# A change to a kernel

A Trainium2 kernel in raw Bass for eight cores. Each change is traced through the code before it is run; then its result is given, and at the end why.

## The inputs

From the reference program:

~~~python
D_MODEL = 1024
BATCH = 4
SEQ = 4096
DEPTH = 1
MEM_LEN = 256
POOL_WINDOWS = (2, 4, 8, 16)
POOL_GROUPS = 4
POOL_GROUP_DIM = D_MODEL // 8
POOL_WIDTH = POOL_GROUPS * POOL_GROUP_DIM
RET_HEADS = 4
RET_QK_DIM = D_MODEL // 8
RET_V_DIM = D_MODEL // 4
RET_QK_WIDTH = RET_HEADS * RET_QK_DIM
RET_V_WIDTH = RET_HEADS * RET_V_DIM
RET_CHUNK = 128
ROPE_BASE = 10000.0
XA_HEADS = 4
XA_HEAD_DIM = D_MODEL // 8
XA_WIDTH = XA_HEADS * XA_HEAD_DIM
N_BRANCHES = 3
IN_WIDTHS = (POOL_WIDTH, RET_QK_WIDTH, RET_QK_WIDTH, RET_V_WIDTH, RET_V_WIDTH, XA_WIDTH, N_BRANCHES * D_MODEL)
N_GROUPS = 4
EXPERTS_PER_GROUP = 8
TOP_K = 2
D_EXPERT = D_MODEL // 4
LN_EPS = 1e-5
ALPHA = (2.0 * DEPTH) ** 0.25
BETA = (8.0 * DEPTH) ** -0.25
kernel_name = 'hybrid_pool_retention_memory_hmoe'
~~~

The reference program's inputs, by name, type and shape, before any split over the cores:

~~~text
x: float32 [4, 4096, 1024]
mem: float32 [4, 256, 1024]
positions: int32 [4, 4096]
w_in: float32 [1, 1024, 7168]
w_pool_grp: float32 [1, 4, 128, 128]
pool_scale: float32 [1, 512]
ret_gn_w: float32 [1, 4, 256]
w_mem_kv: float32 [1, 1024, 1024]
w_br_pool: float32 [1, 512, 1024]
w_br_ret: float32 [1, 1024, 1024]
w_br_xa: float32 [1, 512, 1024]
w_out: float32 [1, 1024, 1024]
ln1_w: float32 [1, 1024]
ln1_b: float32 [1, 1024]
w_grp_router: float32 [1, 1024, 4]
b_grp_router: float32 [1, 4]
w_exp_router: float32 [1, 1024, 32]
b_exp_router: float32 [1, 32]
w_exp_gate: float32 [1, 4, 8, 1024, 256]
w_exp_up: float32 [1, 4, 8, 1024, 256]
w_exp_down: float32 [1, 4, 8, 256, 1024]
ln2_w: float32 [1, 1024]
ln2_b: float32 [1, 1024]
~~~

## The kernel

This version passes the check below. Parts that the changes do not touch are left out, as marked.

~~~python
from contextlib import ExitStack
import numpy as np
import concourse.bass as bass
import concourse.mybir as mybir
from concourse.bass_utils import run_bass_kernel_spmd
F32 = mybir.dt.float32
BF16 = mybir.dt.bfloat16
I32 = mybir.dt.int32
ALU = mybir.AluOpType
AF = mybir.ActivationFunctionType
AX = mybir.AxisListType
D = 1024
SEQ = 4096
T = 2048
NT = 16
# ... lines 16 to 22 left out
NSLOT = 6
# ... lines 24 to 29 left out
COL_POOL, COL_Q, COL_K, COL_V, COL_G, COL_XQ, COL_GATE = 0, 512, 1024, 1536, 2560, 3584, 4096
EARLY = ("wk", "wv0", "wv1", "wq", "wg0", "wg1", "gt1a", "gt1b", "wbr0", "wbr1", "wxq", "wmk", "wmv", "wpool", "gt0a", "gt0b", "gt2a",
         "gt2b", "wbp", "wbx", "wo0", "wo1")
def build_program():
# ... lines 34 to 41 left out
    memT_in = din("memT", [128, 2048])
    w_early = din("w_early", [len(EARLY), 128, 4096])
    w_pool_grp = din("w_pool_grp", [4, 128, 128])
    pool_scale = din("pool_scale", [128, 4])
# ... lines 46 to 55 left out
    c_misc = din("c_misc", [128, 96])
# ... lines 57 to 60 left out
    wb_gu = nc.dram_tensor("wb_gu", [NEXP * 128, 4096], BF16, kind="Internal").ap()
    wb_d = nc.dram_tensor("wb_d", [NEXP * 128, 2048], BF16, kind="Internal").ap()
    c_ident = din("c_ident", [128, 128])
    c_invf = din("c_invf", [128, 64])
    c_mask = din("c_mask", [128, 128])
    c_ret = din("c_ret", [128, 76])
    c_invcnt = din("c_invcnt", [128, 4, 16])
    y_out = nc.dram_tensor("y_out", [T, D], F32, kind="ExternalOutput").ap()
    with ExitStack() as es:
# ... lines 70 to 74 left out
        M = sb("M", [128, 8, T], BF16)
        ACC = sb("ACC", [128, NT, D], F32)
        ring = [sb(f"ring{i}", [128, 4096], BF16) for i in range(NSLOT)]
        UN = sb("UN", [128, 3072], F32)
        lnw = sb("lnw", [128, D], F32)
        lnb = sb("lnb", [128, D], F32)
        identb = sb("identb", [128, 128], BF16)
        invf = sb("invf", [128, 64], F32)
        cret = sb("cret", [128, 76], F32)
        invcnt = sb("invcnt", [128, 4, 16], F32)
        pscale = sb("pscale", [128, 4], F32)
# ... lines 86 to 97 left out
        cmisc = sb("cmisc", [128, 96], F32)
# ... lines 99 to 104 left out
        i4m = cmisc[:, 0:4]
        i8m = cmisc[:, 4:12]
        pcol0 = cmisc[:, 12:13]
        pcol1 = cmisc[:, 13:14]
        jrow = cmisc[:, 16:16 + NDYN]
        e256 = cmisc[:, 32:64]
        dbase = cmisc[:, 64:96]
        h4 = lambda ap: ap.rearrange("p (h c) -> p h c", h=4)
        kdp = cret[:, 0:64]
        kdec = cret[:, 64:68]
        eps2 = cret[:, 68:72]
        mhalf = cret[:, 72:76]
        mask = small[:, 128:256]
        S = h4(lnw[:])
        S_bf = [h4(lnb[:, i * 512:(i + 1) * 512].bitcast(BF16)) for i in range(2)]
# ... lines 120 to 125 left out
        Mb = M[:].rearrange("p k t -> p (k t)")
# ... lines 127 to 136 left out
        PB = [es.enter_context(nc.psum_tensor(f"pb{i}", [128, 1024], F32)) for i in range(4)]
        def bank(i):
            return PB[i // 2][:, (i % 2) * 512:(i % 2) * 512 + 512]
        def bank_bf(i):
            return bank(i).bitcast(BF16)
        xT = A[:]
        SC0 = 32768
        Z = acc_bf16(0, 8 * T).rearrange("p (k t) -> p k t", k=8)
        XP = acc_bf16(SC0, NT * D).rearrange("p (t d) -> p t d", t=NT)
        place_ap = [r[:] for r in ring] + [acc_bf16(SC0 + i * 8192, 4096) for i in range(4)]
        tab_own = UN[:].rearrange("p (t c) -> p t c", t=NT)
        tab_prev = m_f32(0, NT * 192).rearrange("p (t c) -> p t c", t=NT)
# ... lines 149 to 157 stand in the diff
                       "wo0": 0, "wo1": 3}
        exp_place = [4, 5, 1, 2, 0, 3]
        units = []
        for ei in range(NEXP):
            units.append(("s", ei))
            if ei >= 3 and ei % 2 == 1 and (ei - 3) // 2 < NDYN:
                units.append(("d", (ei - 3) // 2))
        NU = len(units)
# ... lines 166 to 191 left out
        def w8(name):
            return place(name).rearrange("p (k n) -> p k n", k=8)
# ... lines 194 to 199 left out
        done_with = {"wk": (s_kq, NT), "wv0": (s_v, NT), "wv1": (s_v, NT), "wq": (s_kq, NT), "wg0": (s_g, NT), "wg1": (s_g, NT),
                     "gt1a": (s_gt1, 16), "gt1b": (s_gt1, 32), "wbr0": (s_br1, 16), "wbr1": (s_br1, 32), "wpool": (s_u, 16),
                     "gt0a": (s_gt02, 32), "gt0b": (s_gt02, 64), "gt2a": (s_gt02, 32), "gt2b": (s_gt02, 64),
                     "wbp": (s_br02, 64), "wbx": (s_br02, 64), "wmk": (s_km, 4), "wmv": (s_vm, 2), "wxq": (s_xq, 16),
# ... lines 204 to 210 left out
        s_id, s_ct, s_pos, s_con, s_gnw = sem("ident"), sem("iota_utri"), sem("pos"), sem("consts"), sem("gnw")
# ... lines 212 to 214 left out
        s_tabd, s_tab, s_ini = sem("tabd"), sem("tab"), sem("ini")
        s_t12, s_t34, s_sub, s_kr, s_kd = sem("t12"), sem("t34"), sem("ksub"), sem("krot"), sem("kd")
        s_gp = sem("gsum")
        s_qkr, s_tp, s_qkT, s_sc, s_smk, s_vd = sem("qkrot"), sem("tp"), sem("qkT"), sem("sc"), sem("smk"), sem("vd")
        s_kv, s_S, s_Sbf, s_y, s_yt = sem("kv"), sem("S"), sem("Sbf"), sem("y"), sem("yt")
        s_sg, s_sgw, s_Z = sem("sg"), sem("sgw"), sem("Z")
        s_nm, s_rstd, s_yn, s_yret = sem("normsteps"), sem("rstd"), sem("yn"), sem("yret")
        s_sig1, s_mm1, s_sig, s_mm, s_Ma, s_M = sem("sig1"), sem("mm1"), sem("sig"), sem("mm"), sem("Ma"), sem("M")
        s_ub, s_tail, s_ps, s_step, s_grp, s_yp, s_pool = sem("ub"), sem("tail"), sem("pooled"), sem("pstep"), sem("grp"), sem("yp"), sem("pool")
        s_mem, s_KmT, s_Vm, s_xqT, s_se, s_mx, s_ex = sem("mem"), sem("KmT"), sem("Vm"), sem("xqT"), sem("scores"), sem("max"), sem("exp_")
# ... lines 225 to 229 left out
        s_sort, s_exp, s_mk, s_cnt, s_oq, s_idx = sem("sort"), sem("exp"), sem("mk"), sem("counts_ranks_lists"), sem("oq"), sem("idx")
        s_zero = sem("zero")
        s_ys = [sem(f"ys{i}") for i in range(4)]
        s_tr, s_xgA, s_xgD, s_sa, s_hT, s_ybA, s_ybD = sem("tr"), sem("xgA"), sem("xgD"), sem("sa"), sem("hT"), sem("ybA"), sem("ybD")
        s_yl = s_xo + [sem("yl2")]
        s_fa, s_fact, s_fd, s_fw, s_fb = sem("fa"), sem("fact"), sem("fd"), sem("fw"), sem("fb")
        s_st = [sem(f"st{i}") for i in range(4)]
        def sp_consts(e):
# ... lines 238 to 244 stand in the diff
        def act_table(e, which):
            e.wait_ge(s_tabd, 5 * which + 5)
            e.activation(out=tabs[1 - which][:, :, 0:128], in_=tmpA, func=AF.Sin, scale=float(-2.0 * np.pi)).then_inc(s_tab, 1)
            e.wait_ge(s_tab, 2 * which + 1)
            e.copy(out=tabs[1 - which][:, :, 128:192], in_=tabs[1 - which][:, :, 0:64]).then_inc(s_tab, 1)
        def dve_table(e, which, part):
            if part == 0:
                e.tensor_tensor(out=tmpA[:, :, 0:64], in0=posf[:, 1 - which, :].unsqueeze(2).broadcast_to([128, NT, 64]),
                                in1=invf[:].unsqueeze(1).broadcast_to([128, NT, 64]), op=ALU.mult).then_inc(s_tabd, 1)
                return
            e.wait_ge(s_tabd, 5 * which + part)
            if part == 1:
                e.tensor_scalar(out=tmpA[:, :, 64:128], in0=tmpA[:, :, 0:64], scalar1=0.25, scalar2=None, op0=ALU.add).then_inc(s_tabd, 1)
            elif part == 2:
                e.tensor_copy(out=tmpI, in_=tmpA).then_inc(s_tabd, 1)
            elif part == 3:
                e.tensor_tensor(out=tmpA, in0=tmpA, in1=tmpI, op=ALU.subtract).then_inc(s_tabd, 1)
            else:
                e.scalar_tensor_tensor(out=tmpA, in0=tmpA, scalar=0.5, in1=tmpA, op0=ALU.is_gt, op1=ALU.subtract).then_inc(s_tabd, 1)
# ... lines 264 to 270 stand in the diff
            e.tensor_copy(out=wr_hif, in_=wr_hi[:]).then_inc(s_ini, 1)
            e.wait_ge(s_ini, 3)
            e.tensor_tensor(out=wr_lo[:], in0=wr32, in1=wr_hif, op=ALU.subtract).then_inc(s_ini, 1)
        XP_PARTS = [(0, 1), (1, 2), (2, 4), (4, 8), (8, 12), (12, 16)]
        kd = m_bf16(12288, NT * 512).rearrange("p (t n) -> p t n", t=NT)
        pt12 = [h4(m_f32(28672, 512)), h4(x1Tlo[:].rearrange("p k c -> p (k c)").bitcast(F32))]
        pt34 = h4(m_f32(30720, 512))
# ... lines 278 to 293 left out
        def pe_prev_k(e, t):
# ... lines 295 to 299 left out
            wv = w8("wk")
            for k in range(8):
                ins = e.matmul(bank(t % 2), lhsT=Z[:, k, t * 128:(t + 1) * 128], rhs=wv[:, k, :], start=(k == 0), stop=(k == 7))
            ins.then_inc(s_k, 1)
        def pe_prev_G(e, t):
            e.wait_ge(s_kd, t + 1)
            for c in range(4):
                ins = e.matmul(bank(2 + c), lhsT=XP[:, t, c * 128:(c + 1) * 128], rhs=kd[:, t, :], start=(t == 0), stop=(t == NT - 1))
            if t == NT - 1:
                ins.then_inc(s_gp, 1)
        def pe_prev(e):
# ... lines 311 to 321 left out
            for c in range(4, 8):
                for t in range(NT):
                    ins = e.matmul(bank(G_bank[c]), lhsT=XP[:, t, c * 128:(c + 1) * 128], rhs=kd[:, t, :], start=(t == 0), stop=(t == NT - 1))
                ins.then_inc(s_gp, 1)
        def pe_prev_S(e):
# ... lines 327 to 330 left out
            for h in range(4):
                wv = w8(("wv0", "wv1")[h // 2])
                for k in range(8):
                    ins = e.matmul(bank(2 + h)[:, 0:256], lhsT=G(k)[:, h * 128:(h + 1) * 128], rhs=wv[:, k, (h % 2) * 256:(h % 2) * 256 + 256],
                                   start=(k == 0), stop=(k == 7))
            ins.then_inc(s_S0, 1)
        def act_xp(e, t):
            e.wait_ge(s_xtp, t + 1)
            if t == NT - 1:
                e.copy(out=xTh[:], in_=tr_bank(t)[:, :, 112:128])
            e.copy(out=Z[:, :, t * 128:(t + 1) * 128], in_=tr_bank(t)).then_inc(s_xT, 1)
        def act_kd(e, t):
            e.wait_ge(s_kr, t + 1)
            for h in range(4):
                ins = e.activation(out=kd[:, t, h * 128:(h + 1) * 128], in_=pt12[t % 2][:, h, :], func=AF.Identity,
                                   scale=kdp[:, 4 * t + h:4 * t + h + 1])
            ins.then_inc(s_kd, 1)
        def act_prev(e):
# ... lines 349 to 355 stand in the diff
                    act_xp(e, t + 2)
                if t == 10:
                    act_table(e, 1)
            for c in (0, 2, 4, 6):
                e.wait_ge(s_gp, max(1, c - 2))
                if c == 4:
                    e.wait_ge(s_k, NT)
# ... lines 363 to 368 stand in the diff
        def dve_prev_rot(e, t):
            src = h4(bank(t % 2))
            cs1 = tab_prev[:, t, 64:192].unsqueeze(1).broadcast_to([128, 4, 128])
            cs2 = tab_prev[:, t, 0:128].unsqueeze(1).broadcast_to([128, 4, 128])
            t12 = pt12[t % 2]
            e.wait_ge(s_k, t + 1)
            if t >= 2:
                e.wait_ge(s_kd, t - 1)
            if t >= 1:
                e.wait_ge(s_kr, t)
            e.tensor_tensor(out=t12, in0=src, in1=cs1, op=ALU.mult).then_inc(s_t12, 1)
            e.tensor_tensor(out=pt34, in0=src, in1=cs2, op=ALU.mult).then_inc(s_t34, 1)
            e.wait_ge(s_t12, t + 1)
            e.tensor_tensor(out=t12[:, :, 0:64], in0=t12[:, :, 0:64], in1=t12[:, :, 64:128], op=ALU.subtract).then_inc(s_sub, 1)
            e.wait_ge(s_t34, t + 1)
# ... lines 384 to 400 stand in the diff
                e.tensor_copy(out=G(c), in_=bank(G_bank[c])).then_inc(s_kr, 1)
        h8 = lambda ap: ap.rearrange("p (h c) -> p h c", h=8)
        t12 = h8(m_f32(0, 1024))
        t34 = h8(m_f32(4096, 1024))
        qk = h8(m_bf16(8192, 1024))
        vd = [h4(m_bf16(10240 + i * 2048, 1024)) for i in range(2)]
        qkT = h8(m_bf16(14336, 1024))
# ... lines 408 to 417 left out
        kqps, yps, vps = PB[0], h4(PB[1][:]), h4(PB[2][:])
        tp6 = bank_bf(6).rearrange("p (k c) -> p k c", k=8)
        yt7 = bank_bf(7).rearrange("p (k c) -> p k c", k=8)
        sc7 = h4(bank(7))
# ... lines 422 to 425 left out
        def pe_two(e, t, pr, names, ready):
            for hf in range(2):
                if ready:
                    e.wait_ge(*landed(names[hf]))
                wv = w8(names[hf])
# ... lines 431 to 438 left out
        def pe_tp(e, t):
            e.wait_ge(s_qkr, t + 1)
            for h in range(8):
                ins = e.transpose(out=tp6[:, h, :], in_=qk[:, h, :], identity=identb[:])
            ins.then_inc(s_tp, 1)
        def pe_yT(e, t):
            e.wait_ge(s_yret, t + 1)
            for k in range(8):
                ins = e.transpose(out=yt7[:, k, :], in_=yret[:, k * 128:(k + 1) * 128], identity=identb[:])
            ins.then_inc(s_yt, 1)
        def pe_own(e):
            e.wait_ge(s_xT, NT + 3)
            e.wait_ge(s_kr, NT + 3)
            pe_kq(e, 0)
            pe_prev_S(e)
            e.wait_ge(s_S, 1)
            pe_two(e, 0, 2, ("wv0", "wv1"), False).then_inc(s_v, 1)
# ... lines 456 to 465 stand in the diff
                e.wait_ge(s_qkT, t + 1)
                if t >= 2:
                    e.wait_ge(s_Z, t - 1)
                for h in range(4):
                    ins = e.matmul(sc7[:, h, :], lhsT=qkT[:, 4 + h, :], rhs=qkT[:, h, :], start=True, stop=True)
                ins.then_inc(s_sc, 1)
                if t + 1 < NT:
                    e.wait_ge(s_S, t + 2)
                    pe_two(e, t + 1, 2, ("wv0", "wv1"), False).then_inc(s_v, 1)
                    e.wait_ge(s_t34, NT + t + 2)
                else:
                    e.wait_ge(s_sg, t)
                pe_two(e, t, 0, ("wg0", "wg1"), t == 0).then_inc(s_g, 1)
                e.wait_ge(s_smk, t + 1)
                e.wait_ge(s_Sbf, t + 1)
                if t > 0:
                    e.wait_ge(s_yn, t)
                for h in range(4):
                    e.matmul(yps[:, h, :], lhsT=smk[:, h, :], rhs=vd[t % 2][:, h, :], start=True, stop=False)
                    ins = e.matmul(yps[:, h, :], lhsT=qkT[:, h, :], rhs=S_bf[t % 2][:, h, :], start=False, stop=True)
                ins.then_inc(s_y, 1)
                if t + 1 < NT:
# ... lines 488 to 495 stand in the diff
                e.wait_ge(s_y, t - 1)
            for h in range(4):
                ins = e.activation(out=vd[t % 2][:, h, :], in_=vps[:, h, :], func=AF.Identity, scale=kdec[:, h:h + 1])
            ins.then_inc(s_vd, 1)
        def act_yn(e, t):
            e.wait_ge(s_nm, 4 * t + 4)
            if t > 0:
# ... lines 503 to 505 left out
            ins.then_inc(s_yn, 1)
        def act_Z(e, t):
            e.wait_ge(s_yt, t + 1)
            e.copy(out=Z[:, :, t * 128:(t + 1) * 128], in_=yt7).then_inc(s_Z, 1)
        def act_own(e):
            act_S0(e)
            act_vd(e, 0)
            for t in range(NT):
# ... lines 514 to 516 left out
                e.copy(out=qkT, in_=tp6).then_inc(s_qkT, 1)
                if t >= 2:
                    act_Z(e, t - 2)
                if t >= 1:
                    act_yn(e, t - 1)
                if t + 1 < NT:
                    act_vd(e, t + 1)
                e.wait_ge(s_g, t + 1)
                if t > 0:
                    e.wait_ge(s_sgw, t)
# ... lines 527 to 533 stand in the diff
            cs2 = tab_own[:, t, 0:128].unsqueeze(1).broadcast_to([128, 8, 128])
            n = NT + t + 1
            e.wait_ge(s_kq, t + 1)
            if t > 0:
                e.wait_ge(s_qkr, t)
            else:
                e.wait_ge(s_kr, NT)
            e.tensor_tensor(out=t12, in0=src, in1=cs1, op=ALU.mult).then_inc(s_t12, 1)
            e.tensor_tensor(out=t34, in0=src, in1=cs2, op=ALU.mult).then_inc(s_t34, 1)
            e.wait_ge(s_t12, n)
            if t > 0:
                e.wait_ge(s_tp, t)
                e.wait_ge(s_kv, t)
            e.tensor_tensor(out=qk[:, :, 0:64], in0=t12[:, :, 0:64], in1=t12[:, :, 64:128], op=ALU.subtract)
            e.wait_ge(s_t34, n)
            e.tensor_tensor(out=qk[:, :, 64:128], in0=t34[:, :, 0:64], in1=t34[:, :, 64:128], op=ALU.add).then_inc(s_qkr, 1)
        def dve_norm(e, t):
            e.wait_ge(s_y, t + 1)
            for h in range(4):
                ins = e.bn_stats(out=stt[:, h, :], in_=yps[:, h, :])
            ins.then_inc(s_nm, 1)
            e.wait_ge(s_nm, 4 * t + 1)
            for h in range(4):
# ... lines 557 to 563 stand in the diff
            e.scalar_tensor_tensor(out=nm, in0=mv[:, :, 0], scalar=-1.0, in1=rstd, op0=ALU.mult, op1=ALU.mult).then_inc(s_nm, 1)
        def pool_rstd(e, t):
            e.wait_ge(s_nm, 4 * t + 3)
            if t > 0:
                e.wait_ge(s_yn, t)
            e.tensor_tensor(out=rstd, in0=ve, in1=mhalf, op=ALU.pow).then_inc(s_rstd, 1)
        def dve_yret(e, t):
            e.wait_ge(s_yn, t + 1)
            e.wait_ge(s_sgw, t + 1)
            if t > 0:
                e.wait_ge(s_yt, t)
            e.tensor_tensor(out=yret, in0=yn, in1=sgw, op=ALU.mult).then_inc(s_yret, 1)
        def dve_own(e):
            e.wait_ge(s_tab, 4)
            e.wait_ge(s_gp, 5)
            dve_rot(e, 0)
# ... lines 580 to 592 stand in the diff
                    e.wait_ge(s_y, t)
                e.tensor_tensor(out=smk, in0=sc7, in1=mask.unsqueeze(1).broadcast_to([128, 4, 128]), op=ALU.mult).then_inc(s_smk, 1)
# ... lines 595 to 600 stand in the diff
            if t >= 2:
                e.wait_ge(s_y, t - 1)
            for h in range(4):
                ins = e.tensor_scalar(out=S_bf[t % 2][:, h, :], in0=S[:, h, :], scalar1=GAMC[h], scalar2=None, op0=ALU.mult)
            ins.then_inc(s_Sbf, 1)
        def pool_sgw(e, t):
            e.wait_ge(s_sg, t + 1)
            if t == 0:
                e.wait_ge(s_gnw, 32)
            else:
                e.wait_ge(s_yret, t)
            for i in range(2):
                ins = e.tensor_tensor(out=sgw[:, i * 512:(i + 1) * 512], in0=sg[:, i * 512:(i + 1) * 512], in1=gnw[i], op=ALU.mult)
            ins.then_inc(s_sgw, 1)
        memT = UN[:, 0:1024].bitcast(BF16).rearrange("p (k m) -> p k m", k=8)
        KmT = UN[:, 1024:1536].bitcast(BF16).rearrange("p (h m) -> p h m", h=4)
# ... lines 617 to 640 stand in the diff
            for it in range(32):
# ... lines 642 to 655 stand in the diff
        P = h4(acc_f32(XA0, 1024))
        Pn = acc_bf16(XA0 + 4096, 1024)
        pT = acc_bf16(XA0 + 6144, 1024).rearrange("p (q s) -> p q s", q=8)
        UW = 16 + 512
        ub = [acc_f32(XA0 + 8192 + i * 2112, UW) for i in range(3)]
        pooled = acc_bf16(XA0 + 14592, 512)
        nmx = [small[:, 48 + i * 4:52 + i * 4] for i in range(2)]
        sums = [small[:, 56 + i * 4:60 + i * 4] for i in range(2)]
        rs = [small[:, 64 + i * 4:68 + i * 4] for i in range(2)]
        scps = h4(PB[1][:])
        pt4 = bank_bf(4).rearrange("p (q s) -> p q s", q=8)
# ... lines 667 to 690 stand in the diff
                e.wait_ge(*landed("wxq"))
                e.wait_ge(s_sig1, 32)
            if n >= 2:
                e.wait_ge(s_xqT, n - 1)
            for k in range(8):
                ins = e.matmul(bank(n % 2), lhsT=w8("wxq")[:, k, h * 128:(h + 1) * 128], rhs=xT[:, k, g * 512:(g + 1) * 512],
                               start=(k == 0), stop=(k == 7))
            ins.then_inc(s_xq, 1)
        def pe_sc(e, i):
            if i % 4 == 0:
# ... lines 701 to 707 stand in the diff
                ins = e.matmul(scps[:, h, :], lhsT=xqT[i // 4 % 2][:, h, (i % 4) * 128:(i % 4) * 128 + 128], rhs=KmT[:, h, :], start=True, stop=True)
            ins.then_inc(s_se, 1)
# ... lines 710 to 716 stand in the diff
                ins = e.transpose(out=pt4[:, q, :], in_=Pn[:, q * 128:(q + 1) * 128], identity=identb[:])
            ins.then_inc(s_pt, 1)
        def pe_pv(e, i):
            e.wait_ge(s_pT, i + 1)
            if i > 0:
                e.wait_ge(s_yx, i)
            for h in range(4):
                for c in range(2):
                    ins = e.matmul(pv5[:, h, :], lhsT=Vm[:, c, h * 128:(h + 1) * 128], rhs=pT[:, 2 * h + c, :], start=(c == 0), stop=(c == 1))
            ins.then_inc(s_pv, 1)
        def pe_pool(e, i):
            gi, g = i // NG, i % NG
# ... lines 729 to 735 stand in the diff
                if i >= 2:
                    e.wait_ge(s_yp, i - 1)
                for k in range(8):
                    ins = e.matmul(bank(7)[:, 0:16], lhsT=wpv[:, k, gi * 128:(gi + 1) * 128], rhs=xTh[:, k, :], start=(k == 0), stop=(k == 7))
            for k in range(8):
                ins = e.matmul(bank(6), lhsT=wpv[:, k, gi * 128:(gi + 1) * 128], rhs=xT[:, k, g * 512:(g + 1) * 512],
                               start=(k == 0), stop=(k == 7))
            ins.then_inc(s_u, 1)
        def pe_grp(e, i):
# ... lines 745 to 749 left out
            e.matmul(bank(7), lhsT=wgrp_b[:, i // NG, :], rhs=pooled, start=True, stop=True).then_inc(s_grp, 1)
# ... lines 751 to 765 left out
        def act_xq(e, n):
# ... lines 767 to 770 left out
            e.activation(out=xqT[g % 2][:, h, :], in_=bank(n % 2), func=AF.Copy, scale=XSC).then_inc(s_xqT, 1)
# ... lines 772 to 778 left out
        def act_pool(e, i):
# ... lines 780 to 783 left out
            if g == 0:
                if i > 0:
                    e.wait_ge(s_ub, i)
                e.copy(out=ub[0][:, 0:16], in_=bank(7)[:, 0:16])
            elif i > 0:
                e.wait_ge(s_tail, (i - 1) // NG * 3 + (i - 1) % NG + 1)
            e.copy(out=ub[0][:, 16:UW], in_=bank(6)).then_inc(s_ub, 1)
        def act_tail(e, i):
            if i % NG < NG - 1:
                e.wait_ge(s_step, i + 1)
                e.wait_ge(s_ps, i + 1)
                e.copy(out=ub[0][:, 0:16], in_=ub[0][:, UW - 16:UW]).then_inc(s_tail, 1)
        def act_yp(e, i):
            gi, g = i // NG, i % NG
            e.wait_ge(s_grp, i + 1)
            e.activation(out=YP[:, gi, g * 512:(g + 1) * 512], in_=bank(7), func=AF.Identity, scale=pscale[:, gi:gi + 1]).then_inc(s_yp, 1)
        def act_yx(e, i):
            e.wait_ge(s_pv, i + 1)
            e.copy(out=YX[:, :, i * 128:(i + 1) * 128], in_=pv5).then_inc(s_yx, 1)
        def act_xa(e):
            e.wait_ge(s_yn, NT)
            e.wait_ge(s_S, NT)
# ... lines 806 to 834 left out
        def pool_pn(e, i):
# ... lines 836 to 838 left out
            e.tensor_tensor(out=h4(Pn), in0=P, in1=rs[i % 2].unsqueeze(2).broadcast_to([128, 4, 256]), op=ALU.mult).then_inc(s_pn, 1)
# ... lines 840 to 844 left out
        def dve_pool(e, i):
            gi, g = i // NG, i % NG
            e.wait_ge(s_ub, i + 1)
            if i > 0:
                e.wait_ge(s_ps, i)
            cur = 0
            for s_ in range(gi + 1):
                sh = 1 << s_
                nxt = 1 if cur != 1 else 2
                ins = e.tensor_tensor(out=ub[nxt][:, sh:UW], in0=ub[cur][:, sh:UW], in1=ub[cur][:, 0:UW - sh], op=ALU.add)
                if s_ < gi:
                    ins.then_inc(s_pool, 1)
                    e.wait_ge(s_pool, own())
                cur = nxt
            ins.then_inc(s_step, 1)
            e.wait_ge(s_step, i + 1)
            if i > 0:
                e.wait_ge(s_grp, i)
            ins = e.scalar_tensor_tensor(out=pooled, in0=ub[cur][:, 16:UW], scalar=float(1.0 / WINS[gi]), in1=ub[0][:, 16:UW],
                                         op0=ALU.mult, op1=ALU.subtract)
            if g == 0:
                ins.then_inc(s_pool, 1)
                e.wait_ge(s_pool, own())
                e.tensor_tensor(out=ub[cur][:, 16:32], in0=ub[cur][:, 16:32], in1=invcnt[:, gi, :], op=ALU.mult).then_inc(s_pool, 1)
                e.wait_ge(s_pool, own())
                ins = e.tensor_tensor(out=pooled[:, 0:16], in0=ub[cur][:, 16:32], in1=ub[0][:, 16:32], op=ALU.subtract)
            ins.then_inc(s_ps, 1)
        def dve_xa(e):
            e.wait_ge(s_yn, NT)
            for i in range(18):
                if i < 16:
                    dve_max(e, i)
# ... lines 877 to 884 stand in the diff
            e.wait_ge(s_yx, 16)
            e.wait_ge(s_yp, 16)
            e.wait_ge(*landed("wbp"))
            e.wait_ge(*landed("wbx"))
            for it in range(32):
                j, g = it // 4, it % 4
                cols = slice(g * 512, (g + 1) * 512)
                jc = slice((j % 4) * 128, (j % 4) * 128 + 128)
                for br in range(2):
                    n = 2 * it + br
                    b = n % 4
                    gn = (("gt0a", "gt0b"), ("gt2a", "gt2b"))[br][it // 16]
                    if it % 16 == 0:
# ... lines 898 to 900 left out
                    for k in range(8):
                        ins = e.matmul(bank(b), lhsT=w8(gn)[:, k, jc], rhs=xT[:, k, cols], start=(k == 0), stop=(k == 7))
# ... lines 903 to 905 left out
                    for k in range(4):
                        ins = e.matmul(bank(4 + b), lhsT=w4(("wbp", "wbx")[br])[:, k, j * 128:(j + 1) * 128], rhs=(YP, YX)[br][:, k, cols],
                                       start=(k == 0), stop=(k == 3))
                    ins.then_inc(s_br02, 1)
        def act_merge02(e):
            e.wait_ge(s_pn, 16)
            e.wait_ge(s_pt, 16)
            for n in range(64):
# ... lines 914 to 916 left out
                e.activation(out=sig[n % 4], in_=bank(n % 4), func=AF.Sigmoid).then_inc(s_sig, 1)
        def dve_merge02(e):
            e.wait_ge(s_yp, 16)
            e.wait_ge(s_ps, 16)
            for it in range(32):
                j, g = it // 4, it % 4
                cols = slice(g * 512, (g + 1) * 512)
                for br in range(2):
                    n = 2 * it + br
                    e.wait_ge(s_br02, n + 1)
                    e.wait_ge(s_sig, n + 1)
                    if it >= 2:
                        e.wait_ge((s_Ma, s_M)[br], it - 1)
                    e.tensor_tensor(out=tm[n % 4], in0=bank(4 + n % 4), in1=sig[n % 4], op=ALU.mult).then_inc(s_mm, 1)
                for br in range(2):
                    n = 2 * it + br
                    e.wait_ge(s_mm, n + 1)
                    if br == 1:
                        e.wait_ge(s_Ma, it + 1)
                    e.tensor_tensor(out=M[:, j, cols], in0=M[:, j, cols], in1=tm[n % 4], op=ALU.add).then_inc((s_Ma, s_M)[br], 1)
        wv_out = [w8("wo0"), w8("wo1")]
# ... lines 938 to 948 left out
        def sp_out(e):
            e.wait_ge(s_yx, 16)
            e.wait_ge(s_se, 16)
            e.dma_start(out=lnw[:], in_=ln1_w.partition_broadcast(128)).then_inc(s_lnw, 16)
            e.dma_start(out=lnb[:], in_=ln1_b.partition_broadcast(128)).then_inc(s_lnw, 16)
# ... lines 954 to 959 left out
        def pe_attn(e, t):
# ... lines 961 to 963 left out
            for hf in range(2):
                for k in range(8):
                    ins = e.matmul(PB[bi][:, hf * 512:(hf + 1) * 512], lhsT=M[:, k, t * 128:(t + 1) * 128], rhs=wv_out[hf][:, k, :],
                                   start=(k == 0), stop=(k == 7))
            ins.then_inc(s_ao, 1)
        def pe_out(e):
# ... lines 970 to 974 left out
            for t in range(NT):
# ... lines 976 to 978 left out
                lg = bank(4 + 2 * bi)[:, 0:36]
# ... lines 980 to 1006 left out
        def act_out(e):
            act_out_sqrt(e, 0)
            act_out_norm(e, 0)
            for t in range(NT):
# ... lines 1011 to 1015 left out
                e.copy(out=hib, in_=buf).then_inc(s_hib, 1)
                e.wait_ge(s_hib, t + 1)
                e.copy(out=ACC[:, t, :], in_=hib).then_inc(s_accc, 1)
# ... lines 1019 to 1025 left out
                e.copy(out=x1T[:, :, t * 128:(t + 1) * 128], in_=bank_bf(4 + 2 * (t % 2)).rearrange("p (k c) -> p k c", k=8)).then_inc(s_x1T, 1)
        def dve_out_res(e, t):
# ... lines 1028 to 1031 left out
            e.scalar_tensor_tensor(out=buf, in0=buf, scalar=ALPHA, in1=PB[t % 2][:], op0=ALU.mult, op1=ALU.add).then_inc(s_res, 1)
# ... lines 1033 to 1042 left out
        def dve_out_rstd(e, t):
# ... lines 1044 to 1047 left out
            e.scalar_tensor_tensor(out=nmr, in0=mv1[:, 0:1], scalar=-1.0, in1=r1, op0=ALU.mult, op1=ALU.mult).then_inc(s_nmr, 1)
        def dve_out_w(e, t):
# ... lines 1050 to 1052 left out
            e.tensor_tensor(out=xo[t % 2], in0=xo[t % 2], in1=lnw[:], op=ALU.mult).then_inc(s_lw, 1)
        def dve_out_b(e, t):
            e.wait_ge(s_lw, t + 1)
            e.tensor_tensor(out=xo[t % 2], in0=xo[t % 2], in1=lnb[:], op=ALU.add).then_inc(s_x1, 1)
        def dve_out(e):
# ... lines 1058 to 1063 left out
            for t in range(NT):
                bi = t % 2
                lg = bank(4 + 2 * bi)[:, 0:36]
# ... lines 1067 to 1118 left out
        XGT = [Ab[:, 8192 + i * 2048:8192 + (i + 1) * 2048].rearrange("p (k s) -> p k s", k=8) for i in range(2)]
# ... lines 1120 to 1124 left out
        rkps = bank(0)
        rk3 = rkps.rearrange("p (t e) -> p t e", t=NT)
        cps = bank(1)[:, 0:32]
        lps = bank(2)[:, 0:2 * NCOL]
# ... lines 1129 to 1132 left out
        def dve_sort(e):
# ... lines 1134 to 1140 left out
            e.scalar_tensor_tensor(out=tg, in0=Lgs, scalar=0.0, in1=io4, op0=ALU.is_equal, op1=ALU.mult).then_inc(s_sort, 1)
# ... lines 1142 to 1146 left out
            e.tensor_tensor(out=E4Mg, in0=E4, in1=oh.unsqueeze(3).broadcast_to([128, NT, 4, 8]), op=ALU.mult).then_inc(s_sort, 1)
# ... lines 1148 to 1150 left out
            for src, m, eq, ii, mk in ((sel, m1, eq1, i1, mk1), (sel2, m2, eq2, i2, mk2)):
                if src is sel2:
                    e.scalar_tensor_tensor(out=sel2, in0=mk1, scalar=-1.0e30, in1=sel, op0=ALU.mult, op1=ALU.add).then_inc(s_sort, 1)
# ... lines 1154 to 1158 left out
                e.tensor_tensor(out=eq, in0=eq, in1=io8, op=ALU.mult).then_inc(s_sort, 1)
# ... lines 1160 to 1165 left out
            for k, mk in ((0, mk1), (1, mk2)):
                ins = e.tensor_tensor(out=MK[:, k].rearrange("p t (g e) -> p t g e", g=4), in0=mk.unsqueeze(2).broadcast_to([128, NT, 4, 8]),
                                      in1=ohb, op=ALU.mult)
# ... lines 1169 to 1190 left out
            e.scalar_tensor_tensor(out=Dv, in0=exf, scalar=128.0, in1=dbase, op0=ALU.mult, op1=ALU.add).then_inc(s_sort, 1)
            e.wait_ge(s_sort, step())
            e.wait_ge(s_cnt, 2)
            e.scalar_tensor_tensor(out=ga, in0=rk3, scalar=256.0, in1=row3(Dv, 32), op0=ALU.is_ge, op1=ALU.mult)
# ... lines 1195 to 1198 left out
            for k in range(2):
                ins = e.tensor_tensor(out=PSEL[:, k], in0=POS, in1=MK[:, k], op=ALU.mult)
# ... lines 1201 to 1212 left out
            for j in range(32):
                e.tensor_scalar(out=OR[:, j, :], in0=iota_b[:], scalar1=rf[:, j:j + 1], scalar2=None, op0=ALU.is_equal)
                e.tensor_scalar(out=OC[:, j, 0:NCOL], in0=iota_b[:, 0:NCOL], scalar1=colf[:, j:j + 1], scalar2=pcol1,
                                op0=ALU.is_equal, op1=ALU.mult)
                ins = e.tensor_scalar(out=OC[:, j, NCOL:2 * NCOL], in0=iota_b[:, 0:NCOL], scalar1=colf[:, j:j + 1], scalar2=float(j),
                                      op0=ALU.is_equal, op1=ALU.mult)
# ... lines 1219 to 1221 left out
            e.tensor_scalar(out=ldd, in0=lps[:, 0:NCOL], scalar1=0.0, scalar2=float(BIGIDX), op0=ALU.is_equal, op1=ALU.mult)
            e.tensor_copy(out=lst, in_=lps[:, 0:NCOL]).then_inc(s_sort, 1)
            e.wait_ge(s_sort, step())
            e.scalar_tensor_tensor(out=ldst, in0=lps[:, NCOL:2 * NCOL], scalar=128.0, in1=ldd, op0=ALU.mult, op1=ALU.add).then_inc(s_sort, 1)
# ... lines 1226 to 1234 left out
            e.scalar_tensor_tensor(out=idw[:], in0=edyn, scalar=128.0, in1=pcol0.broadcast_to([128, NDYN]), op0=ALU.mult, op1=ALU.add).then_inc(s_idx, 1)
# ... lines 1236 to 1245 left out
            e.tensor_tensor(out=w1, in0=w1, in1=pgrp, op=ALU.mult).then_inc(s_sort, 1)
            e.wait_ge(s_sort, step())
            e.tensor_tensor(out=w2, in0=e2, in1=w1, op=ALU.mult).then_inc(s_idx, 1)
# ... lines 1249 to 1316 left out
        def evict_trans(e, u, odd):
            for s, c in enumerate(cols_of[u]):
# ... lines 1319 to 1325 left out
                dst = XGT[u % 2][:, :, s * 128:(s + 1) * 128]
                if odd:
                    e.tensor_copy(out=dst, in_=pt).then_inc(s_xgD, 1)
                else:
                    e.copy(out=dst, in_=pt).then_inc(s_xgA, 1)
        def wname(u, down):
            return ("dn" if down else "gu") + str(u)
        def pe_gu(e, u):
# ... lines 1334 to 1339 left out
            for half in range(2):
# ... lines 1341 to 1343 left out
                for fc in range(2):
                    for k in range(8):
                        ins = e.matmul(bank(half)[:, fc * 256:fc * 256 + n], lhsT=wv[:, k, fc * 128:(fc + 1) * 128], rhs=XGT[p][:, k, 0:n],
# ... lines 1347 to 1363 left out
        def evict_down(e, u, odd):
            for c in cols_of[u]:
# ... lines 1366 to 1373 left out
                else:
                    e.copy(out=yb[q % NYB], in_=PB[1 + q % 2][:]).then_inc(s_ybA, 1)
# ... lines 1376 to 1385 left out
        def act_moe(e):
            evict_trans(e, 0, 0)
            for i in range(NU + 1):
                if i + 1 < NU:
                    evict_trans(e, i + 1, 0)
                if i < NU:
# ... lines 1392 to 1395 left out
                    e.activation(out=sa[i % 2][:, :, 0:n], in_=bank(0).rearrange("p (c n) -> p c n", c=2)[:, :, 0:n], func=AF.Silu).then_inc(s_sa, 1)
                if i > 0:
                    evict_down(e, i - 1, 0)
        def dve_moe(e):
            evict_trans(e, 0, 1)
            for i in range(NU + 1):
                if i + 1 < NU:
                    evict_trans(e, i + 1, 1)
                if i < NU:
# ... lines 1405 to 1409 left out
                    e.tensor_tensor(out=hT[i % 2][:, :, 0:n], in0=bank(1).rearrange("p (c n) -> p c n", c=2)[:, :, 0:n],
                                    in1=sa[i % 2][:, :, 0:n], op=ALU.mult).then_inc(s_hT, 1)
# ... lines 1412 to 1451 left out
        def dve_final(e):
            e.wait_ge(s_idx, 3)
            e.wait_ge(s_lnw, 64)
            for i in range(NT + 2):
                if i < NT:
                    a = ACC[:, i, :]
                    for k, w in ((0, w1), (1, w2)):
# ... lines 1459 to 1463 left out
                        e.scalar_tensor_tensor(out=a, in0=YL[b], scalar=w[:, i:i + 1], in1=a, op0=ALU.mult, op1=ALU.add).then_inc(s_fa, 1)
                if 0 < i <= NT:
# ... lines 1466 to 1468 left out
                    e.tensor_scalar(out=nmean, in0=sm, scalar1=-1.0 / D, scalar2=None, op0=ALU.mult).then_inc(s_fd, 1)
# ... lines 1470 to 1472 left out
                    e.tensor_tensor(out=nm_, in0=nmean, in1=r_, op=ALU.mult).then_inc(s_fd, 1)
                if i > 1:
# ... lines 1475 to 1477 left out
                    e.tensor_tensor(out=o, in0=o, in1=lnw[:], op=ALU.mult).then_inc(s_fw, 1)
                    e.wait_ge(s_fw, t + 1)
                    e.tensor_tensor(out=o, in0=o, in1=lnb[:], op=ALU.add).then_inc(s_fb, 1)
# ... lines 1481 to 1492 left out
        def pool_cast(e, n):
            for _ in range(n):
# ... lines 1495 to 1497 left out
                dst = wb_d[rows, :] if part == 2 else wb_gu[rows, part * 2048:(part + 1) * 2048]
                e.dma_start(out=dst, in_=src).then_inc(s_wc[ei // 8], 16)
        def pool_front(e):
# ... lines 1501 to 1511 left out
            e.wait_ge(s_ini, 4)
# ... lines 1513 to 1531 left out
        def pool_prog(e):
# ... lines 1533 to 1535 left out
            for name in ("wmk", "wmv", "wxq", "wpool", "gt0a", "gt0b"):
                pool_weights(e, name)
            e.wait_ge(s_qkr, NT)
            e.dma_start(out=memT, in_=memT_in.rearrange("p (k m) -> p k m", k=8)).then_inc(s_mem, 16)
            for it in range(32):
                e.wait_ge(s_mm1, it + 1)
                if it % 2 == 1:
                    pool_cast(e, 1)
                if it == 16:
# ... lines 1545 to 1553 left out
            for it in range(32):
                e.wait_ge(s_M, it + 1)
                if it == 0:
# ... lines 1557 to 1581 left out
        def sp_prog(e):
# ... lines 1583 to 1590 left out
            e.dma_start(out=lnw[:], in_=ln2_w.partition_broadcast(128)).then_inc(s_lnw, 16)
            e.dma_start(out=lnb[:], in_=ln2_b.partition_broadcast(128)).then_inc(s_lnw, 16)
# ... lines 1593 to 1644 left out
def _consts(hf):
# ... lines 1646 to 1651 left out
    c["c_mask"] = (np.arange(128)[:, None] <= np.arange(128)[None, :]).astype(np.float32)
# ... lines 1653 to 1658 left out
    c["c_ret"] = cr.astype(np.float32)
# ... lines 1660 to 1663 left out
    c["c_invcnt"] = np.tile(ic[None, :, :], (128, 1, 1)).astype(np.float32)
# ... lines 1665 to 1674 left out
    c["c_misc"] = cm
    return c
def kernel(x, mem, positions, w_in, w_pool_grp, pool_scale, ret_gn_w, w_mem_kv, w_br_pool, w_br_ret,
# ... lines 1678 to 1684 left out
    cols = {"wpool": COL_POOL, "wq": COL_Q, "wk": COL_K, "wv0": COL_V, "wv1": COL_V + 512, "wg0": COL_G, "wg1": COL_G + 512, "wxq": COL_XQ,
            "gt0a": COL_GATE, "gt0b": COL_GATE + 512, "gt1a": COL_GATE + 1024, "gt1b": COL_GATE + 1536, "gt2a": COL_GATE + 2048,
            "gt2b": COL_GATE + 2560}
    other = {"wmk": w_mem_kv[:, 0:512], "wmv": w_mem_kv[:, 512:1024], "wbr0": w_br_ret[:, 0:512], "wbr1": w_br_ret[:, 512:1024],
# ... lines 1689 to 1691 left out
    def early_block(n):
        return rows(w_in[:, cols[n]:cols[n] + 512] if n in cols else other[n])
    positions = np.asarray(positions, dtype=np.int32)
    shared = {
        "w_early": np.stack([early_block(n) for n in EARLY]), "w_pool_grp": f(w_pool_grp)[0],
        "pool_scale": np.ascontiguousarray(f(pool_scale)[0].reshape(4, 128).T), "ret_gn_w": f(ret_gn_w)[0].reshape(1024),
# ... lines 1698 to 1708 left out
    for c in range(8):
# ... lines 1710 to 1719 left out
        m["memT"] = np.ascontiguousarray(mem[b].reshape(256, 8, 128).transpose(2, 1, 0).reshape(128, 2048))
# ... lines 1721 to 1727 left out
~~~

## The check

Each version is built for the chip and then run in the instruction-level simulator with its race detector on. The run must end, and the outputs must be finite and agree with the reference within bounds. A version can fail by a data race, a semaphore race, a deadlock, NaN or inf, wrong values, a read of memory that it has not written, or a refusal by the build. The simulator fills memory that was never written with NaN and refuses most reads of bytes that still belong to an earlier tile.

## Change 1, to the kernel above

~~~diff
--- before.py
+++ after.py
@@ -149,9 +149,9 @@
         tabs = (tab_own, tab_prev)
         tmpA = ring[3][:].bitcast(F32).rearrange("p (t c) -> p t c", t=NT)
         tmpI = ring[4][:].bitcast(I32).rearrange("p (t c) -> p t c", t=NT)
-        wgrp_f = ring[5][:].bitcast(F32)[:, 0:512].rearrange("p (g d) -> p g d", g=4)
-        wr32 = ring[5][:].bitcast(F32)[:, 800:1088].rearrange("p (k n) -> p k n", k=8)
-        wr_hif = ring[5][:].bitcast(F32)[:, 512:800].rearrange("p (k n) -> p k n", k=8)
+        wgrp_f = lnw[:, 0:512].rearrange("p (g d) -> p g d", g=4)
+        wr32 = lnw[:, 512:800].rearrange("p (k n) -> p k n", k=8)
+        wr_hif = lnb[:, 0:288].rearrange("p (k n) -> p k n", k=8)
         early = list(EARLY)
         early_place = {"wk": 0, "wv0": 1, "wv1": 2, "wq": 3, "wg0": 4, "wg1": 5, "gt1a": 6, "gt1b": 7, "wbr0": 8, "wbr1": 9,
                        "wxq": 0, "wmk": 1, "wmv": 2, "wpool": 3, "gt0a": 4, "gt0b": 5, "gt2a": 6, "gt2b": 7, "wbp": 1, "wbx": 2,
@@ -238,7 +238,8 @@
             e.dma_start(out=posi[:, 0, :], in_=pos_own).then_inc(s_pos, 16)
             e.dma_start(out=posi[:, 1, :], in_=pos_prev).then_inc(s_pos, 16)
             e.dma_start(out=invf[:], in_=c_invf).then_inc(s_pos, 16)
-            for dst, src_ in ((cret[:], c_ret), (mask, c_mask), (invcnt[:], c_invcnt), (pscale[:], pool_scale), (cmisc[:], c_misc),
+            e.dma_start(out=cret[:], in_=c_ret).then_inc(s_pos, 16)
+            for dst, src_ in ((mask, c_mask), (invcnt[:], c_invcnt), (pscale[:], pool_scale), (cmisc[:], c_misc),
                               (wr32, w_router.rearrange("(k p) n -> p k n", p=128)), (br32[:], b_router[0].partition_broadcast(128)),
                               (wgrp_f, w_pool_grp.rearrange("g c d -> c g d"))):
                 e.dma_start(out=dst, in_=src_).then_inc(s_con, 16)
@@ -264,7 +265,7 @@
         def dve_consts(e):
             e.memset(onesb[:], 1.0)
             e.memset(epsT[:], LN_EPS)
-            e.wait_ge(s_con, 128)
+            e.wait_ge(s_con, 112)
             e.tensor_copy(out=wgrp_b[:], in_=wgrp_f)
             e.tensor_copy(out=wr_hi[:], in_=wr32).then_inc(s_ini, 1)
             e.wait_ge(s_ini, 2)
@@ -349,7 +350,7 @@
             act_xp(e, 0)
             act_xp(e, 1)
             act_table(e, 0)
-            e.wait_ge(s_con, 128)
+            e.wait_ge(s_pos, 64)
             for t in range(NT):
                 act_kd(e, t)
                 if t + 2 < NT:
@@ -363,6 +364,7 @@
                 e.copy(out=G(c), in_=bank(G_bank[c])).then_inc(s_xT, 1)
         def act_S0(e):
             e.wait_ge(s_S0, 1)
+            e.wait_ge(s_ini, 4)
             for h in range(4):
                 ins = e.copy(out=S[:, h, :], in_=bank(2 + h)[:, 0:256])
             ins.then_inc(s_S, 1)
@@ -384,17 +386,17 @@
             e.wait_ge(s_sub, t + 1)
             e.tensor_tensor(out=t12[:, :, 64:128], in0=pt34[:, :, 0:64], in1=pt34[:, :, 64:128], op=ALU.add).then_inc(s_kr, 1)
         def dve_prev(e):
-            e.wait_ge(s_pos, 48)
+            e.wait_ge(s_pos, 64)
             e.tensor_copy(out=posf[:], in_=posi[:]).then_inc(s_ini, 1)
             e.wait_ge(s_ini, 1)
             for part in range(5):
                 dve_table(e, 0, part)
-            dve_consts(e)
             e.wait_ge(s_tab, 2)
             for t in range(NT):
                 dve_prev_rot(e, t)
                 if t % 2 == 0 and t < 10:
                     dve_table(e, 1, t // 2)
+            dve_consts(e)
             e.wait_ge(s_kd, NT)
             for c in (1, 3, 5, 7):
                 e.wait_ge(s_gp, max(1, c - 2))
@@ -456,10 +458,10 @@
             pe_tp(e, 0)
             for t in range(NT):
                 e.wait_ge(s_vd, t + 1)
-                for h in range(4):
-                    ins = e.matmul(vps[:, h, :], lhsT=qk[:, 4 + h, :], rhs=vd[t % 2][:, h, :], start=True, stop=True)
-                ins.then_inc(s_kv, 1)
                 if t + 1 < NT:
+                    for h in range(4):
+                        ins = e.matmul(vps[:, h, :], lhsT=qk[:, 4 + h, :], rhs=vd[t % 2][:, h, :], start=True, stop=True)
+                    ins.then_inc(s_kv, 1)
                     if t > 0:
                         e.wait_ge(s_sg, t)
                     pe_kq(e, t + 1)
@@ -488,8 +490,6 @@
                     pe_tp(e, t + 1)
                 if t > 0:
                     pe_yT(e, t - 1)
-            e.wait_ge(s_Z, NT - 1)
-            pe_yT(e, NT - 1)
         def act_vd(e, t):
             e.wait_ge(s_v, t + 1)
             if t >= 2:
@@ -527,7 +527,6 @@
                 e.activation(out=sg, in_=PB[0][:], func=AF.Silu).then_inc(s_sg, 1)
             act_Z(e, NT - 2)
             act_yn(e, NT - 1)
-            act_Z(e, NT - 1)
         def dve_rot(e, t):
             src = h8(PB[0][:])
             cs1 = tab_own[:, t, 64:192].unsqueeze(1).broadcast_to([128, 8, 128])
@@ -557,7 +556,10 @@
                 ins = e.bn_aggr(out=mv[:, h, :], in_=stt[:, h, :])
             ins.then_inc(s_nm, 1)
             e.wait_ge(s_nm, 4 * t + 2)
+            if t > 0:
+                e.wait_ge(s_rstd, t)
             e.tensor_tensor(out=ve, in0=mv[:, :, 1], in1=eps2, op=ALU.add).then_inc(s_nm, 1)
+        def dve_nm(e, t):
             if t > 0:
                 e.wait_ge(s_yn, t)
             e.wait_ge(s_rstd, t + 1)
@@ -580,13 +582,16 @@
             for t in range(NT):
                 if t > 0:
                     dve_norm(e, t - 1)
-                e.wait_ge(s_kv, t + 1)
-                e.wait_ge(s_S, t + 1)
-                e.wait_ge(s_Sbf, t + 1)
                 if t + 1 < NT:
+                    e.wait_ge(s_kv, t + 1)
+                    e.wait_ge(s_S, t + 1)
+                    e.wait_ge(s_Sbf, t + 1)
                     for h in range(4):
                         ins = e.scalar_tensor_tensor(out=S[:, h, :], in0=S[:, h, :], scalar=GAMC[h], in1=vps[:, h, :], op0=ALU.mult, op1=ALU.add)
                     ins.then_inc(s_S, 1)
+                if t > 0:
+                    dve_nm(e, t - 1)
+                if t + 1 < NT:
                     dve_rot(e, t + 1)
                 e.wait_ge(s_sc, t + 1)
                 if t > 0:
@@ -595,6 +600,7 @@
                 if t > 0:
                     dve_yret(e, t - 1)
             dve_norm(e, NT - 1)
+            dve_nm(e, NT - 1)
             dve_yret(e, NT - 1)
         def pool_Sbf(e, t):
             e.wait_ge(s_S, t + 1)
@@ -617,24 +623,27 @@
         Vm = UN[:, 1536:2048].bitcast(BF16).rearrange("p (c n) -> p c n", c=2)
         sig1 = [UN[:, 2048 + i * 512:2560 + i * 512] for i in range(2)]
         def pe_merge1(e):
-            e.wait_ge(s_Z, NT)
             for it in range(32):
                 j, g, b = it // 4, it % 4, it % 2
                 cols = slice(g * 512, (g + 1) * 512)
+                if it == 3:
+                    e.wait_ge(s_Z, NT - 1)
+                    pe_yT(e, NT - 1)
+                if it < 4:
+                    e.wait_ge(s_Z, 4 * it + 4)
                 jc = slice((j % 4) * 128, (j % 4) * 128 + 128)
                 gn, bn = ("gt1a", "gt1b")[it // 16], ("wbr0", "wbr1")[it // 16]
                 if it % 16 == 0:
                     e.wait_ge(*landed(gn))
                     e.wait_ge(*landed(bn))
-                if it >= 2:
-                    e.wait_ge(s_sig1, it - 1)
+                e.wait_ge(*((s_sig1, it - 1) if it >= 2 else (s_sg, NT)))
                 for k in range(8):
                     ins = e.matmul(bank(b), lhsT=w8(gn)[:, k, jc], rhs=xT[:, k, cols], start=(k == 0), stop=(k == 7))
                 ins.then_inc(s_gt1, 1)
                 if it >= 2:
                     e.wait_ge(s_mm1, it - 1)
                 for k in range(8):
-                    ins = e.matmul(bank(2 + b), lhsT=w8(bn)[:, k, jc], rhs=Z[:, k, cols], start=(k == 0), stop=(k == 7))
+                    ins = e.matmul(bank(4 + b), lhsT=w8(bn)[:, k, jc], rhs=Z[:, k, cols], start=(k == 0), stop=(k == 7))
                 ins.then_inc(s_br1, 1)
         def act_merge1(e):
             e.wait_ge(s_qkr, NT)
@@ -642,14 +651,18 @@
                 e.wait_ge(s_gt1, it + 1)
                 if it >= 2:
                     e.wait_ge(s_mm1, it - 1)
+                if it == 3:
+                    act_Z(e, NT - 1)
                 e.activation(out=sig1[it % 2], in_=bank(it % 2), func=AF.Sigmoid).then_inc(s_sig1, 1)
         def dve_merge1(e):
-            e.wait_ge(s_yt, NT)
+            e.wait_ge(s_yn, NT)
             for it in range(32):
                 j, g, b = it // 4, it % 4, it % 2
+                if it == 7:
+                    e.wait_ge(s_yt, NT)
                 e.wait_ge(s_br1, it + 1)
                 e.wait_ge(s_sig1, it + 1)
-                e.tensor_tensor(out=M[:, j, g * 512:(g + 1) * 512], in0=bank(2 + b), in1=sig1[b], op=ALU.mult).then_inc(s_mm1, 1)
+                e.tensor_tensor(out=M[:, j, g * 512:(g + 1) * 512], in0=bank(4 + b), in1=sig1[b], op=ALU.mult).then_inc(s_mm1, 1)
         XA0 = SC0 + 16384
         YX, YP = Z[:, 0:4, :], Z[:, 4:8, :]
         xqT = [h4(t_[:].bitcast(BF16)) for t_ in (lnw, lnb)]
@@ -667,24 +680,26 @@
         pv5 = h4(bank(5))
         def pe_mem(e):
             e.wait_ge(s_mem, 16)
+            e.wait_ge(s_Z, NT)
+            e.wait_ge(s_yn, NT)
             e.wait_ge(*landed("wmk"))
             for h in range(4):
                 for k in range(8):
-                    ins = e.matmul(bank(4 + h)[:, 0:256], lhsT=w8("wmk")[:, k, h * 128:(h + 1) * 128], rhs=memT[:, k, :], start=(k == 0), stop=(k == 7))
+                    ins = e.matmul(bank((6, 7, 2, 3)[h])[:, 0:256], lhsT=w8("wmk")[:, k, h * 128:(h + 1) * 128], rhs=memT[:, k, :], start=(k == 0), stop=(k == 7))
                 ins.then_inc(s_km, 1)
             e.wait_ge(*landed("wmv"))
             for c in range(2):
                 e.wait_ge(s_KmT, c + 1)
                 for k in range(8):
-                    ins = e.matmul(bank(4 + c), lhsT=memT[:, k, c * 128:(c + 1) * 128], rhs=w8("wmv")[:, k, :], start=(k == 0), stop=(k == 7))
+                    ins = e.matmul(bank(6 + c), lhsT=memT[:, k, c * 128:(c + 1) * 128], rhs=w8("wmv")[:, k, :], start=(k == 0), stop=(k == 7))
                 ins.then_inc(s_vm, 1)
         def act_mem(e):
             for h in range(4):
                 e.wait_ge(s_km, h + 1)
-                e.copy(out=KmT[:, h, :], in_=bank(4 + h)[:, 0:256]).then_inc(s_KmT, 1)
+                e.copy(out=KmT[:, h, :], in_=bank((6, 7, 2, 3)[h])[:, 0:256]).then_inc(s_KmT, 1)
             for c in range(2):
                 e.wait_ge(s_vm, c + 1)
-                e.copy(out=Vm[:, c, :], in_=bank(4 + c)).then_inc(s_Vm, 1)
+                e.copy(out=Vm[:, c, :], in_=bank(6 + c)).then_inc(s_Vm, 1)
         def pe_xq(e, n):
             g, h = n // 4, n % 4
             if n == 0:
@@ -701,7 +716,6 @@
                 e.wait_ge(s_xqT, i + 4)
             if i == 0:
                 e.wait_ge(s_KmT, 4)
-                e.wait_ge(s_mm1, 32)
             else:
                 e.wait_ge(s_ex, i)
             for h in range(4):
@@ -710,7 +724,7 @@
         def pe_pt(e, i):
             e.wait_ge(s_pn, i + 1)
             if i == 0:
-                e.wait_ge(s_Vm, 2)
+                e.wait_ge(s_mm1, 32)
             else:
                 e.wait_ge(s_pT, i)
             for q in range(8):
@@ -729,7 +743,7 @@
             wpv = w8("wpool")
             if i == 0:
                 e.wait_ge(*landed("wpool"))
-                e.wait_ge(s_KmT, 4)
+                e.wait_ge(s_Vm, 2)
             else:
                 e.wait_ge(s_ub, i)
             if g == 0:
@@ -877,8 +891,8 @@
                 if 1 <= i <= 16:
                     dve_pT(e, i - 1)
                 if i < 16:
+                    dve_pool(e, i)
                     dve_rs(e, i)
-                    dve_pool(e, i)
         sig = [acc_f32(XA0 + i * 2048, 512) for i in range(4)]
         tm = [acc_bf16(XA0 + 8192 + i * 1024, 512) for i in range(4)]
         def pe_merge02(e):
~~~

### Trace

1. The hunks, in order.
 - a: `wgrp_f`, `wr32` move from `ring[5]` to `lnw[:, 0:512]` and `lnw[:, 512:800]`; `wr_hif` moves to `lnb[:, 0:288]`.
 - b: the `cret` load increments `s_pos` instead of `s_con`.
 - c: `dve_consts` waits `s_con` 112.
 - d: `act_prev` waits `s_pos` 64 instead of `s_con` 128.
 - e: `act_S0` gains `s_ini` 4.
 - f: `dve_prev` waits `s_pos` 64; `dve_consts` runs after the rotation loop.
 - g: the last `s_kv` matmul group is dropped.
 - h: `pe_yT(15)` and `act_Z(15)` leave the own phase.
 - i: `dve_norm` splits into `dve_norm` and `dve_nm`, with a new `s_rstd` wait.
 - j: merge1 uses banks 4 and 5 for the branch; `pe_yT(15)`, `act_Z(15)` enter it at it == 3; new waits.
 - k: `pe_mem` banks become 6, 7, 2, 3, then 6, 7.
 - l: waits in `pe_sc`, `pe_pt`, `pe_pool` change; `dve_pool` precedes `dve_rs`.

2. Counts of b, c, d, f. The loop has `mask, invcnt, pscale, cmisc, wr32, br32, wgrp_f`: seven, 7·16 = 112, matching the wait. `s_pos` has posi twice, invf, cret: 64. Every wait takes the full total, so no partial count passes early. Does anyone else wait on `s_con` 128? Printed lines show only these two users; any others would be in left-out lines. `act_kd` reads `kdp` from `cret`, covered by `s_pos` 64. ACT's old `s_con` wait also covered later ACT readers: `pscale` in `act_yp` is reached after `act_S0`'s `s_ini` 4, which DVE raises after `s_con` 112. `kdec` is in `cret`. `mask` on DVE follows `s_con`.

3. `lnw`, `lnb` as staging. S is all of `lnw`, `S_bf` is `lnb`. First writer of S is `act_S0`, now behind `s_ini` 4. That count comes from the `wr_lo` subtraction, after `wr_hif` was read; the `wgrp_b` copy carries no increment but is earlier on DVE, which is strict FIFO, and its copy precedes two increments, each followed by a wait on the later. Does `s_ini` 4 prove the `wgrp_f` copy finished? It does: the copy stands ahead of the incrementing instructions in DVE's strict FIFO queue, so their completion covers it. In the old code `ring[5]` carried the same relation to a later load. `S_bf` is written by Pool after `s_S` 1, transitively after. The ordering closes.

4. `s_ini` counts under the move. `posf` copy gives 1; then `wr_hi` gives 2, `wr_hif` 3, `wr_lo` 4. Waits 1, 2, 3 are unchanged in order. Pool's `s_ini` 4 in `pool_front` gates its following lines, which are left out; now it comes later. Could that be a cycle? DVE reaches `dve_consts` after `dve_prev_rot(15)`, needing `s_k` 16, `s_kd`, `s_tab` 2. PE's `pe_prev_k` needs `wk` landed and Z. If Pool issues wk after `s_ini` 4, it deadlocks. The order of `pool_front` around the wait stands in left-out lines. Old `ring[5]` held the staging, and place 5 is `wg1`; so the likely reason for the wait is guarding the `wg1` load, which comes after wk, wv0, wv1, wq, wg0 in `EARLY`. On ring 3 and 4, `wq` and `wg0` overwrite `tmpA` and `tmpI`, needing the second table. PE before the last kd needs only `wk`, so a wait before `wg1` is harmless: `pe_kq` follows `s_kr` NT + 3. Nothing printed shows a cycle.

5. The second table inside the loop. `act_prev` at t == 10 runs `act_table(1)`, waiting `s_tabd` 10; DVE issues parts at t = 0, 2, 4, 6, 8. `dve_consts` moving does not touch this. `act_xp` and ACT's G copies behind `s_gp` have no dependence on it; DVE's G copies stand behind it, and its `s_con` 112 comes from SP DMAs with no shown wait. `posi`, `invf` stay ordered.

6. Dropped kv at t = 15. `s_kv` ends at 15. Users: `dve_own` waits t + 1 only when t + 1 < 16, so at most 15; `dve_rot(t)` waits t ≤ 15. `act_vd(t)` has left lines, t ≤ 15; the old last group was read by nobody, since S stopped at t = 14. `s_S` ends at 16 either way: 1 plus 15. `act_xa` waits `s_S` NT = 16, met. `pe_pv` uses other semaphores. The removed `s_kv`/`s_S`/`s_Sbf` waits at t = 15: smk write at 15 waits `s_sc` 16 and `s_y` 15. `s_Sbf` 16 on PE is met by `pool_Sbf(15)` on `s_S` 16.

7. The split norm. Steps within t: `s_nm` +1 stats, +1 aggr, +1 ve, +1 nm in `dve_nm`; between ve and nm only S update, with `s_S`. The `ve` overwrite waits `s_rstd` t, so Pool's previous read is complete. `stt` and `mv` for t+1: `dve_norm(t+1)` follows `dve_nm(t)` on DVE, whose nm read of `mv` is followed by rot and others, and `s_nm` 4t+5 by then. `rstd` overwritten on Pool waits `s_yn` t, and nm reads rstd before yn(t) begins. `act_yn` waits `s_nm` 4t+4. Does the later nm cause a cycle? `dve_norm(t-1)` at loop t needs `s_y` t; the S update needs `s_kv` t+1 and `s_Sbf` t+1. PE emits kv(t) at the top of t after `s_vd` t+1. ACT's `act_vd(t)` is issued in iteration t−1 after `act_yn(t-2)`, which needs nm(t−2), already passed in loop t−1. So kv(t) does not need nm(t−1). `pool_Sbf(t)` needs `s_S` t+1 and `s_y` t−1. Pool's order of `pool_rstd` and `pool_Sbf` is in left-out lines; `pool_rstd(t-1)` needs `s_nm` 4t−1, now before the S update, and `pool_Sbf(t)` needs `s_S` t+1 from loop t−1; either order proceeds.

8. PE's it < 3 in merge1. `wait s_Z` 4·it+4: 4, 8, 12, then at it 3 `s_Z` 15, `pe_yT(15)`, `s_Z` 16. ACT `act_own` ends with `act_Z(14)` giving 15 and `act_yn(15)`. `pe_yT(15)` waits `s_yret` 16, from `dve_yret(15)` last in `dve_own`, before `dve_merge1`. ACT at it 3 waits `s_gt1` 4, then `act_Z(15)`. On PE, it 3's gt1 group lies after `s_Z` 16, so `s_gt1` reaches 4 only after `s_Z` 16, which only ACT's `act_Z(15)` supplies, and that line stands behind ACT's `e.wait_ge(s_gt1, it + 1)` with it == 3.

9. Is that truly a cycle? `if it < 4: e.wait_ge(s_Z, 4 * it + 4)` at it = 3 asks 16, placed before the `s_gt1` matmuls. `s_gt1` increments: one per it, and `done_with` totals "gt1a" 16, "gt1b" 32 show no extra. `s_Z` increments: `act_Z` only, in `act_own` at t−2 for t = 2..15 gives 14, then `act_Z(14)` gives 15. No other printed increment exists. The excerpt of `act_merge1` has one hidden line between `s_qkr` and the body, which is the unprinted `for it in range(32):` with its body following: numbered line 642 alone sits between hunks, and in the hunk context the line before `e.wait_ge(s_gt1, it + 1)` is the `for` itself. The `s_gt1` wait precedes `act_Z` in that body. PE waits for 16 with 15 available; ACT waits for 4 with 3 available. DVE then stops at it 3 on `s_br1` 4.

10. Remaining places. Merge1 banks 4, 5 are the old `vps`, last used by `pe_two` of v(15), read by `act_vd(15)`; `s_sg` 16 orders ACT past it. Banks 0, 1 wait `s_sg` 16. `yt7` in bank 7 and `yps` in 2, 3 stay apart from 0, 1, 4, 5. M writes over `yret` scratch are guarded at it 7 by `s_yt` 16, by the authored placement; M's exact overlap is partly left out. `pe_mem`'s banks 2, 3 wait `s_yn` 16 and bank 7 waits `s_Z` 16. `pe_pool` on banks 6, 7 waits `s_Vm` 2.

11. Weighing. The mutual wait of step 9 needs no timing; PE stops before the fourth `s_gt1` group and ACT before the sixteenth `s_Z`. It is met on every schedule, ahead of the memory attention and everything after it. The forecast is a hang in the first merge.

Verdict before the run: it deadlocks (chance of passing: 4 in 100).

### Result

The version deadlocked.

~~~text
DeadlockException: Deadlock detected!
simulate(): machine quiescent with 5 timeline(s) still parked — deadlock:
  Core 0: PE waits for ACT, ACT waits for PE.
  Core 0: PE is stuck at I-2051 (EventSemaphore, just before kernel.py:641): s_Z (Sem173) is 15 and must be >= 16. ACT I-8841 (TensorCopy, kernel.py:509) would add 1, but comes 3 instructions after I-8838, where ACT is stuck.
  Core 0: ACT is stuck at I-8838 (EventSemaphore, just before kernel.py:509): s_gt1 (Sem121) is 3 and must be >= 4. PE I-2060 (Matmult, kernel.py:641) would add 1, but comes 9 instructions after I-2051, where PE is stuck; 28 more instructions would add to it.
  Core 0: SP is stuck at I-13940 (EventSemaphore, just before kernel.py:1320): s_gt02 (Sem123) is 0 and must be >= 32. PE I-3420 (Matmult, kernel.py:916) would add 1, but comes 1369 instructions after I-2051, where PE is stuck; 63 more instructions would add to it.
  Core 0: DVE is stuck at I-11011 (EventSemaphore, just before kernel.py:665): s_br1 (Sem122) is 3 and must be >= 4. PE I-2069 (Matmult, kernel.py:646) would add 1, but comes 18 instructions after I-2051, where PE is stuck; 28 more instructions would add to it.
  Core 0: PL is stuck at I-13353 (EventSemaphore, just before kernel.py:1513): s_mm1 (Sem179) is 3 and must be >= 4. DVE I-11013 (TensorTensor, kernel.py:665) would add 1, but comes 2 instructions after I-11011, where DVE is stuck; 28 more instructions would add to it.
~~~

## Trying a fix

Steps 8 and 9 found this fault: PE holds `s_Z` 15 against 16 and ACT holds `s_gt1` 3 against 4. A repair must run `act_Z(e, NT - 1)` ahead of ACT's fourth `s_gt1` wait; hoisting it there leaves PE's new waits as the change wrote them.

~~~diff
--- before.py
+++ after.py
@@ -649,9 +649,9 @@
             e.wait_ge(s_qkr, NT)
             for it in range(32):
+                if it == 3:
+                    act_Z(e, NT - 1)
                 e.wait_ge(s_gt1, it + 1)
                 if it >= 2:
                     e.wait_ge(s_mm1, it - 1)
-                if it == 3:
-                    act_Z(e, NT - 1)
                 e.activation(out=sig1[it % 2], in_=bank(it % 2), func=AF.Sigmoid).then_inc(s_sig1, 1)
         def dve_merge1(e):
~~~

After three sigmoids ACT waits only for `s_yt` 16. PE reaches `pe_yT(e, NT - 1)` with `s_Z` 15 and `s_yret` 16, neither of which needs the fourth gate group, so `s_Z` becomes 16 and both engines go on. No count changes. The risk lies in what the hang hid: the memory banks, the moved `s_Vm` wait, and `dve_pool` before `dve_rs`, whose counterparts on PE and ACT are partly in left-out lines. Chance of passing: 82 in 100.

The patched version passed the check.

The pass confirms the order: with `act_Z(e, NT - 1)` ahead of ACT's fourth `s_gt1` wait, the merge ends and the phases behind it pass too, on the simulator and not on a chip. The patch cures the fault and keeps every hunk of the change; it adds no wait and changes no count. The try's "must" is too strict: by the code, moving PE's `s_Z` 16 wait behind the fourth gate group, ahead of the branch matmuls that read `Z`, would also break the cycle (not run). The memory banks, the moved `s_Vm` wait and `dve_pool` before `dve_rs` passed only together, so none is proven alone.

## Why change 1 failed

The deciding rule is that each engine meets the waits in its stream in order, so an increment placed behind a wait cannot help that wait's own supplier. It is seen in the code and the message; the Trainium skill's PSUM page calls ScalarE's queue strict FIFO. Before the change `act_own` ended with `act_Z(e, NT - 1)`, ahead of any `s_gt1` wait. A chip would likely hang the same way on every schedule (not run).

The trace in hindsight. Steps 8 and 9 decided it, and the patched version's pass bears them out.

Step 3 undercounts in "its copy precedes two increments": three follow, on `wr_hi`, `wr_hif` and `wr_lo`, of which only the first two are followed by a wait on DVE. Step 6 is false in "`act_vd(t)` has left lines": it is printed whole, diff and kernel together, and has no `s_kv` wait. Step 9 is false in "the unprinted `for it in range(32):`": the kernel prints that line. It is also false in "numbered line 642 alone sits between hunks": the `for` is line 641, and line 642 is the `s_gt1` wait that opens the next hunk. So "in the hunk context the line before" that wait is false as well: no hunk of the change prints the `for`.

Step 4 guessed at `pool_front` from left-out lines; step 10's remark on M and `yret` also rested on them. The failing run had already reached the first merge on PE, ACT, DVE and Pool, so the cycles doubted in steps 4 and 7 do not occur. The patched version ran to the end with no race reported, which fits step 10.

To carry over. When a tail step moves into another phase's loop at a given trip, check on both engines that no wait ahead of its supplier depends on work that the other engine issues only after waiting for that step.
